# Two-layer block with indexed sparse attention, pooled branch and gated merges

A Trainium2 kernel in Tile, and a series of changes to it. Each change is traced through the code, then its result is given.

The kernel runs two layers over 528 tokens (16 meta tokens and 512 inputs), with weights streamed through `chunk()` and split into high and low float32r parts for three-term matmuls on the tensor engine. Every `group_done()` advances a counter, fires the delayed functions in `pend`, and pumps generators in `fill` at `rate[0]` steps per group, so indexing, top-k selection and attention are interleaved with the dense matmul groups. `topk_steps` marks 128 keys per query in `SC[i]` by 16 rounds of `max` and `match_replace`, then turns the marks into a mask of 0 or `BIG` that `logits` adds to negated logits. The tensor engine follows code order; the other engines are ordered by tracked data dependencies and by slot releases. Large buffers share single slots under tags such as `"C"`, `"D"` and `"Ahi"`, and the rotating tags `"P"`, `"B"`, `"L"` and `"tt"` and the PSUM banks `"d"` and `"a"` have a few slots each; the PSUM bank `"v"` has one.

## The inputs

The reference program's inputs, by name, type and shape:

~~~text
x: float32 [1, 512, 1024]
meta_tokens: float32 [16, 1024]
norm_gain: float32 [2, 1024]
w_in: float32 [2, 1024, 4808]
q_norm_gain: float32 [2, 64]
k_norm_gain: float32 [2, 64]
pool_w: float32 [2, 4, 128, 128]
pool_b: float32 [2, 512]
pool_scale: float32 [2, 512]
w_branch_a: float32 [2, 512, 1024]
w_branch_b: float32 [2, 512, 1024]
w_out: float32 [2, 1024, 1024]
~~~

## The kernel

This version passes the check below.

~~~python
from collections import deque
from contextlib import ExitStack
import concourse.bass as bass
import concourse.tile as tile
from concourse import mybir
from concourse._compat import with_exitstack
F32 = mybir.dt.float32
F32R = mybir.dt.float32r
AF = mybir.ActivationFunctionType
OP = mybir.AluOpType
AX = mybir.AxisListType
def mark(label):
    pass
D = 1024
KT = D // 128
T = 528
NM = 16
NH = 8
HD = 64
EPS = 1e-6
BIG = 1e30
TAKEN = -3e38
IDX_SCALE = (NH ** -0.5) * (HD ** -0.5)
TOK = [(0, 16), (16, 128), (144, 128), (272, 128), (400, 128)]
HB = 272
NCOL = 968
LB = 6
LAG = 2
R_TOPK = 1.25
S_TOPK = 2
R_ATT = 1.05
NK = [144, 272, 400, 528]
KPARTS = [[(0, 272)], [(0, 272)], [(0, 400)], [(0, 272), (272, 256)]]
@with_exitstack
def tile_block(ctx: ExitStack, tc: tile.TileContext, x, meta, w_in, pool_w, w_a, w_b, w_out, rows, hgain, c_tab, out):
    nc = tc.nc
    pe, act, dve, gp = nc.tensor, nc.scalar, nc.vector, nc.gpsimd
    one = ctx.enter_context(tc.tile_pool(name="one", bufs=1))
    wpool = ctx.enter_context(tc.tile_pool(name="wpool", bufs=2))
    tmp = ctx.enter_context(tc.tile_pool(name="tmp", bufs=2))
    psum = ctx.enter_context(tc.tile_pool(name="psum", bufs=4, space=bass.MemoryType.PSUM))
    ctx.enter_context(tc.manual_schedule(engines={mybir.EngineType.PE}))
    def f(ap):
        return ap.bitcast(F32)
    BANKS = {"d": 3, "a": 4, "v": 1}
    def bank(tag, dt=F32):
        return psum.tile([128, 512], dt, tag=tag, name=tag, bufs=BANKS[tag])
    def w_rows(w, c0, cols):
        return w.rearrange("(k p) e -> p k e", p=128)[:, :, c0:c0 + cols]
    chunks = []
    for l in range(2):
        wi = w_rows(w_in[l], 0, w_in.shape[2])
        chunks.append([(wi[:, :, 512:640], 0), (wi[:, :, 2688:2816], 128)])
        order = [2176, 2432, 1664, 1920, 1408, 1152, 0, 640, 896, 256, 3784, 4040, 4296, 4552]
        chunks += [[(wi[:, :, c:c + 256], 0)] for c in order]
        chunks += [[(w_rows(w_b[l], c, 512), 0)] for c in (0, 512)]
        chunks += [[(wi[:, :, c:c + 256], 0)] for c in (2760, 3016, 3272, 3528)]
        chunks += [[(w_rows(w_a[l], c, 512), 0)] for c in (0, 512)]
        chunks += [[(w_rows(w_out[l], c, 256), 0)] for c in (0, 256, 512, 768)]
    W = {"load": 0, "prep": 0, "use": 0}
    raws, ready = {}, {}
    def w_load():
        c = W["load"]
        if c >= len(chunks):
            return
        W["load"] += 1
        kt = chunks[c][0][0].shape[1]
        cols = 2048 // kt
        raws[c] = []
        for s in range(2):
            r = wpool.tile([128, kt // 2, cols], F32, tag="raw", name="raw", bufs=3)
            for src, o in chunks[c]:
                nc.sync.dma_start(r[:, :, o:o + src.shape[2]], src[:, s * kt // 2:(s + 1) * kt // 2, :])
            raws[c].append(r)
    prep_q = deque()
    def w_prep_enqueue():
        c = W["prep"]
        if c >= len(chunks):
            return
        W["prep"] += 1
        kt = chunks[c][0][0].shape[1]
        cols = 2048 // kt
        hi = wpool.tile([128, kt, cols], F32R, tag="whi", name="whi")
        lo = wpool.tile([128, kt, cols], F32R, tag="wlo", name="wlo")
        ready[c] = (hi, lo)
        def step(s):
            r = raws[c][s]
            a, b = s * kt // 2, (s + 1) * kt // 2
            act.copy(hi[:, a:b], r)
            dve.tensor_sub(lo[:, a:b], r, f(hi[:, a:b]))
            if s == 1:
                del raws[c]
                w_load()
        prep_q.append(lambda: step(0))
        prep_q.append(lambda: step(1))
    def flush_prep():
        while prep_q:
            prep_q.popleft()()
    def chunk():
        flush_prep()
        c = W["use"]
        W["use"] += 1
        w = ready.pop(c)
        w_prep_enqueue()
        return w
    pend = deque()
    fill = deque()
    count = [0]
    rate = [1]
    def later(fn, n=2):
        pend.append((count[0] + n, fn))
    def pump(n=1):
        for _ in range(n):
            while fill:
                try:
                    next(fill[0])
                    break
                except StopIteration:
                    fill.popleft()
    credit = [0.0]
    anchors = deque()
    def last_dve():
        for ins in reversed(nc.cur_bb.bb.instructions):
            if ins.engine == mybir.EngineType.DVE:
                return ins
    def group_done():
        count[0] += 1
        anchors.append(last_dve())
        if len(anchors) > LAG + 1:
            anchors.popleft()
        if prep_q:
            prep_q.popleft()()
        due = [p for p in pend if p[0] <= count[0]]
        for p in due:
            pend.remove(p)
        for p in due:
            p[1]()
        credit[0] += rate[0]
        n = int(credit[0])
        credit[0] -= n
        pump(n)
    def flush():
        while pend:
            pend.popleft()[1]()
    def drain():
        while fill:
            pump()
    warm = one.tile([128, 1], F32, name="warm")
    ones = one.tile([128, 1], F32, name="ones")
    dve.memset(ones, 1.0)
    act.activation(warm, ones, AF.Exp)
    consts = one.tile([128, NCOL], F32, name="consts")
    par = one.tile([32, 128], F32, name="par")
    gains = one.tile([128, 2, 2, 64], F32, name="gains")
    xt = one.tile([128, 4, D], F32, tag="C", name="xt")
    mt = one.tile([16, D], F32, tag="Alo", name="mt")
    dma = nc.sync.dma_start
    dma(consts[:, :328], c_tab[:, :328])
    dma(mt, meta)
    dma(xt[:, 0, :], x[0, 0:128, :])
    dma(par, rows)
    dma(xt[:, 1, :], x[0, 128:256, :])
    w_load()
    for t in range(2, 4):
        dma(xt[:, t, :], x[0, t * 128:(t + 1) * 128, :])
    dma(consts[:, 328:], c_tab[:, 328:])
    dma(gains, bass.AP(tensor=hgain.tensor, offset=hgain.offset, ap=[[0, 128], [128, 2], [64, 2], [1, 64]]))
    w_load()
    ident = consts[:, 0:128]
    rect = consts[:, 128:192].rearrange("p (g c) -> p g c", g=4)
    repl = consts[:16, 192:320]
    hmask = consts[:, 320:328]
    ctab = consts[:, 328:648].rearrange("p (t d) -> p t d", t=5)
    stab = consts[:, 648:968].rearrange("p (t d) -> p t d", t=5)
    identr = one.tile([128, 128], F32R, name="identr")
    act.copy(identr, ident)
    mhalf = one.tile([128, 1], F32, name="mhalf")
    dve.memset(mhalf, -0.5)
    parT = one.tile([128, 32], F32, name="parT")
    psc = one.tile([128, 8], F32, name="psc")
    res = one.tile([128, KT, T], F32, name="res")
    KK = one.tile([128, 2, T], F32R, name="KK")
    KI = {}
    V = one.tile([128, 4, 64], F32, name="V")
    VM = one.tile([16, 64], F32, name="VM")
    wab = one.tile([128, 4, NH], F32, name="wab")
    wsg = one.tile([128, 4, NH], F32, name="wsg")
    Cq = one.tile([128, 5, 64], F32, name="Cq")
    Sq = one.tile([128, 5, 64], F32, name="Sq")
    Ck = one.tile([128, 5, 64], F32, name="Ck")
    Sk = one.tile([128, 5, 64], F32, name="Sk")
    BV = one.tile([128, 4, 2, 64], F32, name="BV")
    def small(n, name):
        return tmp.tile([128, n], F32, tag=f"sm{n}", name=name, bufs=6)
    def tables(l):
        gk = tmp.tile([128, 64], F32, tag="gk", name="gk", bufs=1)
        gp.tensor_scalar(gk, gains[:, 1, l], -0.125, None, op0=OP.mult)
        gq = gains[:, 0, l]
        def bc(g):
            return g[:, None, :].to_broadcast([128, 5, 64])
        def sw(g):
            return g.rearrange("p (a d) -> p a d", a=2)[:, None, ::-1, :].to_broadcast([128, 5, 2, 32])
        s4 = stab.rearrange("p t (a d) -> p t a d", a=2)
        for tab, g, w in ((Ck, gk, Sk), (Cq, gq, Sq)):
            gp.tensor_tensor(tab, ctab, bc(g), op=OP.mult)
            gp.tensor_tensor(w.rearrange("p t (a d) -> p t a d", a=2), s4, sw(g), op=OP.mult)
    def inv_rms(o, i, n):
        gp.tensor_scalar(o, i, 1.0 / n, EPS, op0=OP.mult, op1=OP.add)
        gp.tensor_tensor(o, o, mhalf[:o.shape[0], :1].to_broadcast(list(o.shape)), op=OP.pow)
    HT = {}
    def norm_half(l, hf, rstd):
        a, n = (0, HB) if hf == 0 else (HB, T - HB)
        rb = bank("a")
        for t in ((0, 1, 2) if hf == 0 else (3, 4)):
            s, m = TOK[t]
            pe.transpose(rb[:, s - a:s - a + m], rstd[:m, t:t + 1].to_broadcast([m, 128]), ident[:m, :m])
        hi = one.tile([128, KT, n], F32R, tag=f"h{hf}hi", name=f"h{hf}hi")
        lo = one.tile([128, KT, n], F32R, tag=f"h{hf}lo", name=f"h{hf}lo")
        HT[hf] = (hi, lo)
        for k in range(KT):
            t = tmp.tile([128, HB], F32, tag="tt", name="t", bufs=6)
            dve.scalar_tensor_tensor(t[:, :n], res[:, k, a:a + n], parT[:, l * 8 + k:l * 8 + k + 1], rb[:, :n],
                                     op0=OP.mult, op1=OP.mult)
            act.copy(hi[:, k], t[:, :n])
            (gp if k % 2 else dve).tensor_sub(lo[:, k], t[:, :n], f(hi[:, k]))
    def tok_group(t, w):
        s, m = TOK[t]
        hf = 0 if t <= 2 else 1
        o = s - hf * HB
        hi, lo = HT[hf]
        ps = bank("d")
        for k in range(KT):
            for j, (h, ww) in enumerate(((hi, w[0]), (hi, w[1]), (lo, w[0]))):
                pe.matmul(ps[:m, :256], h[:, k, o:o + m], ww[:, k, :], start=k == 0 and j == 0,
                          stop=k == KT - 1 and j == 2)
        return ps
    def dense(w, mt_, hf, o, n, rhs, kt=KT):
        ps = bank("d")
        hi, lo = rhs
        wh, wl = w
        for k in range(kt):
            lh, ll = wh[:, k, mt_ * 128:(mt_ + 1) * 128], wl[:, k, mt_ * 128:(mt_ + 1) * 128]
            for j, (a, b) in enumerate(((lh, hi), (lh, lo), (ll, hi))):
                pe.matmul(ps[:, :n], a, b[:, k, o:o + n], start=k == 0 and j == 0, stop=k == kt - 1 and j == 2)
        return ps
    def swapped(ap, h):
        return ap.rearrange("p (h a d) -> p h a d", h=h, a=2)[:, :, ::-1, :]
    def kv_post(l, t, ps):
        s, m = TOK[t]
        p2 = ps[:m, :256].rearrange("p (g c) -> p g c", g=2)[:, :, 0:64]
        sq = tmp.tile([128, 64], F32, tag="tt", name="sq", bufs=6)
        ss = small(1, "ss")
        act.activation(sq[:m], ps[:m, 0:64], AF.Square, accum_out=ss[:m])
        rk = small(1, "rk")
        inv_rms(rk[:m], ss[:m], HD)
        t1 = tmp.tile([128, HB], F32, tag="tt", name="t1", bufs=6)
        t2 = tmp.tile([128, HB], F32, tag="tt", name="t2", bufs=6)
        v1 = t1[:m, :128].rearrange("p (g d) -> p g d", g=2)
        for g, (C, S) in enumerate(((Ck, Sk), (ctab, stab))):
            dve.tensor_tensor(v1[:, g], p2[:, g], C[:m, t], op=OP.mult)
            dve.tensor_tensor(t2[:m, 64 * g:64 * g + 64].rearrange("p (a d) -> p a d", a=2),
                              p2[:, g].rearrange("p (a d) -> p a d", a=2)[:, ::-1, :],
                              S[:m, t].rearrange("p (a d) -> p a d", a=2), op=OP.mult)
        if t:
            act.activation(V[:, t - 1, :], ps[:, 64:128], AF.Copy, scale=0.5)
            act.activation(wab[:, t - 1], ps[:, 192:200], AF.Abs, scale=IDX_SCALE)
            act.activation(wsg[:, t - 1], ps[:, 192:200], AF.Sign)
        else:
            act.activation(VM, ps[:m, 64:128], AF.Copy, scale=0.5)
            def meta_values():
                rp = bank("a")
                pe.matmul(rp[:, :64], repl, VM, start=True, stop=True)
                for h in range(NH):
                    dve.tensor_scalar(BV[:, h // 2, h % 2, :], rp[:, :64], hmask[:, h:h + 1], None, op0=OP.mult)
            later(meta_values, 3)
        dve.tensor_add(t1[:m, :128], t1[:m, :128], t2[:m, :128])
        dve.tensor_scalar(t1[:m, :64], t1[:m, :64], rk[:m], None, op0=OP.mult)
        ks = tmp.tile([128, 4, 128], F32R, tag="P", name="ks", bufs=3)
        k4 = ks[:m].rearrange("p (g a) (b d) -> p g a b d", g=2, b=2)
        b1 = v1[:, :, None, :].to_broadcast([m, 2, 2, 64])
        act.copy(k4[:, :, 0], b1)
        dve.tensor_sub(k4[:, :, 1], b1, f(k4[:, :, 0]))
        def trans():
            tp = bank("a", F32R)
            for j in range(4):
                pe.transpose(tp[:, j * 128:j * 128 + m], ks[:m, j, :], identr[:m, :m])
            t4 = f(tp).rearrange("p (g j c) -> p g j c", g=2, j=2)
            act.copy(KK[:, :, s:s + m], t4[:, 0, :, :m])
            act.copy(KI[0][:, :, s:s + m], t4[:, 1, :, :m])
        later(trans, 4)
    def q_post(t, ps, normed, dst):
        s, m = TOK[t]
        p3 = ps[:m, :256].rearrange("p (h d) -> p h d", h=4)
        t1 = tmp.tile([128, HB], F32, tag="tt", name="t1", bufs=6)
        t2 = tmp.tile([128, HB], F32, tag="tt", name="t2", bufs=6)
        v1 = t1[:m, :256].rearrange("p (h d) -> p h d", h=4)
        if normed:
            sq = tmp.tile([128, HB], F32, tag="tt", name="sq", bufs=6)
            act.activation(sq[:m, :256], ps[:m, :256], AF.Square)
            ss = small(4, "ss4")
            dve.tensor_reduce(ss[:m], sq[:m, :256].rearrange("p (h d) -> p h d", h=4), axis=AX.X, op=OP.add)
            rq = small(4, "rq")
            inv_rms(rq[:m], ss[:m], HD)
            C, S = Cq[:m, t], Sq[:m, t]
        else:
            C, S = ctab[:m, t], stab[:m, t]
        dve.tensor_tensor(v1, p3, C[:, None, :].to_broadcast([m, 4, 64]), op=OP.mult)
        dve.tensor_tensor(t2[:m, :256].rearrange("p (h a d) -> p h a d", h=4, a=2), swapped(ps[:m, :256], 4),
                          S.rearrange("p (a d) -> p a d", a=2)[:, None, :, :].to_broadcast([m, 4, 2, 32]), op=OP.mult)
        gp.tensor_tensor(t1[:m, :256], t1[:m, :256], t2[:m, :256], op=OP.add)
        if normed:
            dve.tensor_tensor(v1, v1, rq[:m, :, None].to_broadcast([m, 4, 64]), op=OP.mult)
        qs = tmp.tile([128, 4, 128], F32R, tag="P", name="qs", bufs=3)
        act.copy(qs[:m, :, 0:64], v1)
        dve.tensor_sub(qs[:m, :, 64:128], v1, f(qs[:m, :, 0:64]))
        def trans():
            tp = bank("a", F32R)
            for h in range(4):
                pe.transpose(tp[:, h * 128:h * 128 + m], qs[:m, h, :], identr[:m, :m])
            act.copy(dst, f(tp).rearrange("p (h c) -> p h c", h=4)[:, :, :m])
        later(trans, 4)
    SC = {}
    def index_steps(i, g, qS):
        n = NK[i]
        for hh in range(4):
            h = 4 * g + hh
            r = tmp.tile([128, 544], F32, tag="L", name="r", bufs=LB)
            for o, w in KPARTS[i]:
                ps = bank("a")
                pe.matmul(ps[:, :w], qS[:, hh, :], KI[0][:, 0, o:o + w], start=True, stop=False)
                pe.matmul(ps[:, :w], qS[:, hh, :], KI[0][:, 1, o:o + w], start=False, stop=True)
                e = min(w, n - o)
                act.activation(r[:, o:o + e], ps[:, :e], AF.Relu, scale=wab[:, i, h:h + 1])
            if h == 0:
                SC[i] = tmp.tile([128, n], F32, tag=f"sc{i}", name=f"sc{i}", bufs=1)
                dve.tensor_scalar(SC[i], r[:, :n], wsg[:, i, 0:1], 0.0, op0=OP.mult, op1=OP.add)
            else:
                dve.scalar_tensor_tensor(SC[i], r[:, :n], wsg[:, i, h:h + 1], SC[i], op0=OP.mult, op1=OP.add)
            yield
        if g == 1:
            dve.memset(SC[i][0:64, n - 64:n], -BIG)
    def topk_steps(tiles):
        for rnd in range(16):
            m8 = {}
            for i in tiles:
                m8[i] = small(8, "m8")
                with tc.issue_after(anchors[0]):
                    dve.max(m8[i], SC[i])
            yield
            for i in tiles:
                with tc.issue_after(anchors[0]):
                    dve.match_replace(SC[i], m8[i], SC[i], TAKEN)
            yield
        for i in tiles:
            n = NK[i]
            dve.tensor_scalar(SC[i], SC[i], TAKEN, BIG, op0=OP.not_equal, op1=OP.mult)
            if i == 0:
                dve.memset(SC[0][0:64, n - 64:n], BIG)
        yield
    QS = {}
    SIL = {}
    split_q = []
    def attention(ensure):
        st, pvs, pms = {}, {}, {}
        def logits(u):
            i, j = divmod(u, 4)
            n = NK[i]
            mn, sm, rs = small(2, "mn"), small(2, "sm"), small(2, "rs")
            if j == 0:
                ensure(i)
                pms[i] = tmp.tile([128, NH, 16], F32, tag="pm", name="pm")
            L = []
            for hh in range(2):
                h = 2 * j + hh
                qS = QS[i, h // 4][:, h % 4, :]
                lt = tmp.tile([128, 544], F32, tag="L", name="lt", bufs=LB)
                L.append(lt)
                for pi, (o, w) in enumerate(KPARTS[i]):
                    ps = bank("a")
                    pe.matmul(ps[:, :w], qS, KK[:, 0, o:o + w], start=True, stop=False)
                    pe.matmul(ps[:, :w], qS, KK[:, 1, o:o + w], start=False, stop=True)
                    e = min(w, n - o)
                    dve.tensor_tensor_reduce(lt[:, o:o + e], ps[:, :e], SC[i][:, o:o + e], 1.0,
                                             3e38 if pi == 0 else mn[:, hh:hh + 1], op0=OP.add, op1=OP.min,
                                             accum_out=mn[:, hh:hh + 1])
                act.activation(lt[:, :n], lt[:, :n], AF.Exp, scale=-1.0, bias=mn[:, hh:hh + 1],
                               accum_out=sm[:, hh:hh + 1])
            dve.reciprocal(rs, sm)
            for hh in range(2):
                act.activation(L[hh][:, 16:n], L[hh][:, 16:n], AF.Copy, scale=rs[:, hh:hh + 1])
                dve.tensor_scalar(pms[i][:, 2 * j + hh, :], L[hh][:, 0:16], rs[:, hh:hh + 1], None, op0=OP.mult)
            st[u] = L
        def turn(u):
            i = u // 4
            L = st[u]
            pts = []
            for b0 in range(1, i + 2, 2):
                bs = [b for b in (b0, b0 + 1) if b <= i + 1]
                tp = bank("a")
                for x_, b in enumerate(bs):
                    for p in range(2):
                        c = (2 * x_ + p) * 128
                        pe.transpose(tp[:, c:c + 128], L[p][:, TOK[b][0]:TOK[b][0] + 128], ident)
                pt = tmp.tile([128, 4, 128], F32, tag="P", name="pt", bufs=3)
                act.copy(pt[:, :2 * len(bs)], tp[:, :256 * len(bs)].rearrange("p (a c) -> p a c", c=128))
                pts.append((bs, pt))
            st[u] = pts
        def values(u):
            i, j = divmod(u, 4)
            if j == 0:
                pvs[i] = bank("v")
            for bs, pt in st.pop(u):
                for x_, b in enumerate(bs):
                    for p in range(2):
                        pe.matmul(pvs[i][64 * p:64 * p + 64, j * 128:(j + 1) * 128], V[:, b - 1, :],
                                  pt[:, 2 * x_ + p, :], start=j == 0 and b == 1, stop=False, skip_group_check=True)
        def meta_turn(i):
            tp = bank("a")
            pe.transpose(tp[:, :128], pms[i].rearrange("p h c -> p (h c)"), ident)
            pt = tmp.tile([128, 128], F32, tag="ptm", name="ptm", bufs=1)
            act.copy(pt, tp[:, :128])
            pms[i] = pt
        def meta_values(i):
            for j in range(4):
                pe.matmul(pvs[i][:, j * 128:(j + 1) * 128], BV[:, j].rearrange("p a d -> p (a d)"), pms[i],
                          start=False, stop=True, skip_group_check=True)
            s = TOK[i + 1][0]
            dst = SIL["a"][:, :, s:s + 128]
            dve.tensor_tensor(dst, pvs[i].rearrange("p (a c) -> p a c", a=4), dst, op=OP.mult)
            split_q.append((s, 128))
        for u in range(-2, 17):
            if u + 2 < 16:
                logits(u + 2)
            if u >= 1:
                values(u - 1)
                if u % 4 == 0:
                    meta_values(u // 4 - 1)
            yield
            if 0 <= u < 16:
                turn(u)
                if u % 4 == 3:
                    meta_turn(u // 4)
            yield
    def meta_attn(qm):
        ps = bank("a")
        q = qm.rearrange("p h c -> p (h c)")
        pe.matmul(ps[:, :16], q, KK[:, 0, 0:16], start=True, stop=False)
        pe.matmul(ps[:, :16], q, KK[:, 1, 0:16], start=False, stop=True)
        mn, sm = small(1, "mmn"), small(1, "msm")
        lt = tmp.tile([128, 544], F32, tag="L", name="lt", bufs=LB)
        dve.tensor_reduce(mn, ps[:, :16], axis=AX.X, op=OP.min)
        act.activation(lt[:, :16], ps[:, :16], AF.Exp, scale=-1.0, bias=mn, accum_out=sm)
        yield
        rs = small(1, "mrs")
        dve.reciprocal(rs, sm)
        dve.tensor_scalar(lt[:, :16], lt[:, :16], rs, None, op0=OP.mult)
        yield
        tp = bank("a")
        pe.transpose(tp[:16, :128], lt[:, :16], ident)
        pt = tmp.tile([128, 4, 2, 16], F32, tag="P", name="pt", bufs=3)
        dve.tensor_copy(pt[:16], tp[:16, :128].rearrange("p (a b c) -> p a b c", a=4, b=2))
        yield
        pv = bank("v")
        for p in range(2):
            pe.matmul(pv[64 * p:64 * p + 64, :64], VM, pt[:16, :, p, :], start=True, stop=True)
        dst = SIL["a"][:, :, 0:16]
        dve.tensor_tensor(dst, pv[:, :64].rearrange("p (a c) -> p a c", a=4), dst, op=OP.mult)
        split_q.append((0, 16))
        yield
    ss0 = one.tile([128, 5], F32, name="ss0")
    rstd = one.tile([128, 5], F32, name="rstd0")
    dve.memset(ss0, 1.0)
    junk = one.tile([128, D], F32, tag="Ahi", name="junk")
    junk2 = one.tile([128, D], F32, tag="D", name="junk2")
    def x_half(hf):
        a, n = (0, HB) if hf == 0 else (HB, T - HB)
        ts_ = (0, 1, 2) if hf == 0 else (3, 4)
        for t in ts_:
            s, m = TOK[t]
            src = mt if t == 0 else xt[:, t - 1, :]
            if t:
                act.activation(junk[:m], src, AF.Square, accum_out=ss0[:m, t:t + 1])
            else:
                dve.scalar_tensor_tensor(junk2[:m], src, 1.0, src, op0=OP.mult, op1=OP.mult,
                                         accum_out=ss0[:m, t:t + 1])
        c = slice(0, 3) if hf == 0 else slice(3, 5)
        inv_rms(rstd[:, c], ss0[:, c], D)
        for k in range(KT):
            tp = bank("d" if k % 2 else "a")
            for t in ts_:
                s, m = TOK[t]
                src = mt if t == 0 else xt[:, t - 1, :]
                pe.transpose(tp[:, s - a:s - a + m], src[:, k * 128:(k + 1) * 128], ident[:m, :m])
            (act.copy if k % 2 else dve.tensor_copy)(res[:, k, a:a + n], tp[:, :n])
    mark("start")
    tp = bank("a")
    pe.transpose(tp[:, :32], par, ident[:32, :32])
    dve.tensor_copy(parT, tp[:, :32])
    dve.tensor_scalar(psc, parT[:, 24:32], 0.5, None, op0=OP.mult)
    w_prep_enqueue()
    x_half(0)
    flush_prep()
    norm_half(0, 0, rstd)
    def second_half():
        x_half(1)
        tables(0)
        norm_half(0, 1, rstd)
    hooks = {2: second_half}
    for l in range(2):
        full = [(0, 0, HB, 0), (1, HB, T - HB, 0)]
        halves = full if l == 0 else [(0, 16, HB - 16, 16), (1, HB, T - HB, 0)]
        mark(f"{l}kv")
        wk = chunk()
        flush_prep()
        w = chunk()
        KI[0] = one.tile([128, 2, T], F32R, tag="C", name="KI")
        rate[0] = 3
        held = []
        def index_queries(t, g, w):
            qi = tmp.tile([128, 4, 128], F32R, tag="B", name="qi", bufs=9)
            q_post(t, tok_group(t, w), False, qi)
            later(lambda: fill.append(index_steps(t - 1, g, qi)), 5)
        for e, (what, t) in enumerate((("k", 0), ("k", 1), ("k", 2), ("q", 1), ("q", 2), ("k", 3), ("k", 4),
                                       ("q", 3), ("q", 4))):
            if e in hooks:
                hooks[e]()
            if what == "k":
                held.append((t, tok_group(t, wk)))
                if l or t >= 2:
                    for tt, ps in held:
                        kv_post(l, tt, ps)
                    held.clear()
            else:
                index_queries(t, 0, w)
            group_done()
        mark(f"{l}qidx")
        w = chunk()
        for t in range(1, 5):
            index_queries(t, 1, w)
            group_done()
        if l == 0:
            qm = one.tile([128, NH, 16], F32R, name="qm")
        def queries(g):
            mark(f"{l}q")
            w = chunk()
            for t in range(0 if l == 0 else 1, 5):
                if t == 0:
                    dst = qm[:, 4 * g:4 * g + 4, :]
                else:
                    dst = QS[t - 1, g] = tmp.tile([128, 4, 128], F32R, tag="B", name="qq", bufs=9)
                q_post(t, tok_group(t, w), True, dst)
                group_done()
        mark(f"{l}gate_b")
        sb = one.tile([128, 4, T], F32, tag="D", name="silb")
        for c in range(2):
            w = chunk()
            for mi in range(2):
                j = 2 * c + mi
                for hf, a, n, o in halves:
                    ps = dense(w, mi, hf, o, n, HT[hf])
                    th = tmp.tile([128, HB], F32, tag="tt", name="th", bufs=6)
                    act.activation(th[:, :n], ps[:, :n], AF.Tanh, scale=0.5)
                    dve.scalar_tensor_tensor(sb[:, j, a:a + n], th[:, :n], 1.0, ps[:, :n], op0=OP.add, op1=OP.mult)
                    group_done()
        mark(f"{l}u_b")
        pw = one.tile([128, 4, 128], F32, tag="pw", name="pw")
        nc.sync.dma_start(pw, pool_w[l].rearrange("g c d -> c g d"))
        mhi = one.tile([128, 4, T], F32R, tag="Ahi", name="mhi")
        mlo = one.tile([128, 4, T], F32R, tag="Alo", name="mlo")
        def mix(j, u, pj, l=l, pw=pw, sb=sb, mhi=mhi, mlo=mlo, halves=halves):
            for hf, a, n, o in halves:
                ps = bank("a")
                pe.matmul(ps[:, :n], pw[:, j, :], pj[:, 16 + a:16 + a + n], start=True, stop=True)
                b = parT[:, 16 + 4 * l + j:17 + 4 * l + j]
                s = psc[:, 4 * l + j:4 * l + j + 1]
                d = sb[:, j, a:a + n]
                dve.scalar_tensor_tensor(d, ps[:, :n], b, d, op0=OP.add, op1=OP.mult)
                act.activation(mhi[:, j, a:a + n], d, AF.Copy, scale=s)
                dve.scalar_tensor_tensor(mlo[:, j, a:a + n], d, s, f(mhi[:, j, a:a + n]), op0=OP.mult,
                                         op1=OP.subtract)
        drain()
        rate[0] = R_TOPK
        fill.append(topk_steps([0, 1]))
        fill.append(topk_steps([2, 3]))
        for c in (1, 0):
            w = chunk()
            for mi in (1, 0):
                j = 2 * c + mi
                u = tmp.tile([128, 544], F32, tag="L", name="u", bufs=LB)
                gp.memset(u[:, 0:16], 0.0)
                for hf, a, n, o in full:
                    ps = dense(w, mi, hf, o, n, HT[hf])
                    act.copy(u[:, 16 + a:16 + a + n], ps[:, :n])
                    group_done()
                cur, spare = u, None
                for e in range(j + 1):
                    d = 1 << e
                    lo_ = 2 * d - 1
                    nxt = spare if spare is not None else tmp.tile([128, 544], F32, tag="L", name="us", bufs=LB)
                    gp.tensor_tensor(nxt[:, lo_:544], cur[:, lo_:544], cur[:, lo_ - d:544 - d], op=OP.add)
                    spare = cur if cur is not u else None
                    cur = nxt
                wnd = float(2 << j)
                gp.tensor_tensor(cur[:, 16:32], cur[:, 16:32], rect[:, j, :], op=OP.mult)
                dve.scalar_tensor_tensor(cur[:, 16:544], cur[:, 16:544], 1.0 / wnd, u[:, 16:544], op0=OP.mult,
                                         op1=OP.subtract)
                later(lambda j=j, u=u, cur=cur: mix(j, u, cur), 4)
        queries(0)
        mark(f"{l}gate_a")
        sa = one.tile([128, 4, T], F32, tag="D", name="sila")
        SIL["a"] = sa
        for c in range(2):
            w = chunk()
            for mi in range(2):
                j = 2 * c + mi
                for hf, a, n, o in halves:
                    ps = dense(w, mi, hf, o, n, HT[hf])
                    th = tmp.tile([128, HB], F32, tag="tt", name="th", bufs=6)
                    act.activation(th[:, :n], ps[:, :n], AF.Tanh, scale=0.5)
                    dve.scalar_tensor_tensor(sa[:, j, a:a + n], th[:, :n], 1.0, ps[:, :n], op0=OP.add, op1=OP.mult)
                    group_done()
        queries(1)
        if l == 0:
            tables(1)
        mark(f"{l}mergeb")
        zb = one.tile([128, KT, T], F32, tag="C", name="zb")
        ta = {}
        def merge(w, j0, dst):
            for mi in range(2):
                j = j0 + mi
                if dst is None:
                    ta[j] = tmp.tile([128, T], F32, tag="B", name="ta", bufs=9)
                for hf, a, n, o in halves:
                    ps = dense(w, mi, hf, o, n, HT[hf])
                    act.activation(ta[j][:, a:a + n] if dst is None else dst[:, j, a:a + n], ps[:, :n], AF.Tanh,
                                   scale=0.5)
                    group_done()
        w = chunk()
        merge(w, 0, zb)
        sel = list(fill)
        fill.clear()
        def both():
            def select(n):
                while n and sel:
                    try:
                        next(sel[0])
                        n -= 1
                    except StopIteration:
                        sel.pop(0)
            if l == 0:
                yield from meta_attn(qm)
            part = 0.0
            def ensure(i):
                while len(sel) > (1 if i < 2 else 0):
                    select(1)
            for _ in attention(ensure):
                part += S_TOPK
                select(int(part))
                part -= int(part)
                yield
        fill.append(both())
        rate[0] = R_ATT
        for c in range(1, 4):
            merge(chunk(), 2 * c, zb)
        for c in range(2):
            w = chunk()
            for mi in range(4):
                j = 4 * c + mi
                for hf, a, n, o in halves:
                    ps = dense(w, mi, hf, a, n, (mhi, mlo), kt=4)
                    d = zb[:, j, a:a + n]
                    dve.scalar_tensor_tensor(d, d, 1.0, ps[:, :n], op0=OP.add, op1=OP.mult)
                    if hf:
                        group_done()
        ahi = one.tile([128, 4, T], F32R, tag="Ahi", name="ahi")
        alo = one.tile([128, 4, T], F32R, tag="Alo", name="alo")
        def splits():
            while split_q:
                a, n = split_q.pop(0)
                act.copy(ahi[:, :, a:a + n], sa[:, :, a:a + n])
                dve.tensor_sub(alo[:, :, a:a + n], sa[:, :, a:a + n], f(ahi[:, :, a:a + n]))
        mark(f"{l}mergea")
        for c in range(4):
            merge(chunk(), 2 * c, None)
            splits()
        drain()
        splits()
        mark(f"{l}y_a")
        Z = {}
        for hf, a, n, o in halves:
            nn = HB if hf == 0 else T - HB
            Z[hf] = (one.tile([128, KT, nn], F32R, tag=f"h{hf}hi", name=f"z{hf}hi"),
                     one.tile([128, KT, nn], F32R, tag=f"h{hf}lo", name=f"z{hf}lo"))
        for c in range(2):
            w = chunk()
            for mi in range(4):
                j = 4 * c + mi
                for hf, a, n, o in halves:
                    ps = dense(w, mi, hf, a, n, (ahi, alo), kt=4)
                    d = ta[j][:, a:a + n]
                    dve.scalar_tensor_tensor(d, d, 1.0, ps[:, :n], op0=OP.add, op1=OP.mult)
                    dve.tensor_add(d, d, zb[:, j, a:a + n])
                    act.copy(Z[hf][0][:, j, o:o + n], d)
                    gp.tensor_sub(Z[hf][1][:, j, o:o + n], d, f(Z[hf][0][:, j, o:o + n]))
                    if hf:
                        group_done()
        mark(f"{l}w_out")
        if l == 0:
            sq = tmp.tile([128, 544], F32, tag="L", name="sqs", bufs=LB)
            rstd = one.tile([128, 5], F32, name="rstd1")
            mm = one.tile([128, 5], F32, name="msq")
            dve.memset(mm, 1.0)
            def out_group(w, mi, j, halves):
                for hf, a, n, o in halves:
                    ps = dense(w, mi, hf, o, n, Z[hf])
                    d = res[:, j, a:a + n]
                    dve.scalar_tensor_tensor(d, ps[:, :n], 0.5, d, op0=OP.mult, op1=OP.add)
                    if j == 0:
                        act.activation(sq[:, a:a + n], d, AF.Square)
                    else:
                        t = tmp.tile([128, HB], F32, tag="tt", name="tq", bufs=6)
                        act.activation(t[:, :n], d, AF.Square)
                        gp.tensor_tensor(sq[:, a:a + n], sq[:, a:a + n], t[:, :n], op=OP.add)
                    group_done()
            def stats(hf):
                sp = bank("a")
                for t in ((0, 1, 2) if hf == 0 else (3, 4)):
                    s, m = TOK[t]
                    pe.matmul(sp[:m, t:t + 1], sq[:, s:s + m], ones, start=True, stop=True)
                    dve.tensor_copy(mm[:m, t:t + 1], sp[:m, t:t + 1])
                c = slice(0, 3) if hf == 0 else slice(3, 5)
                inv_rms(rstd[:, c], mm[:, c], D)
            for c in range(2):
                w = chunk()
                for mi in range(2):
                    out_group(w, mi, 2 * c + mi, halves)
            w2 = chunk()
            flush_prep()
            w3 = chunk()
            for hs in (halves[:1], halves[1:]):
                for c, w in ((2, w2), (3, w3)):
                    for mi in range(2):
                        out_group(w, mi, 2 * c + mi, hs)
                if hs[0][0] == 0:
                    later(lambda: stats(0), 1)
                    later(lambda: norm_half(1, 0, rstd), 2)
            hooks = {1: lambda: stats(1), 2: lambda: norm_half(1, 1, rstd)}
        else:
            for c in range(4):
                w = chunk()
                for t in range(1, 5):
                    s, m = TOK[t]
                    hf = 0 if t <= 2 else 1
                    o = s - hf * HB
                    tp = bank("a")
                    for b in range(2):
                        pe.transpose(tp[:, b * 128:(b + 1) * 128], res[:, 2 * c + b, s:s + 128], ident)
                    rt = tmp.tile([128, HB], F32, tag="tt", name="rt", bufs=6)
                    act.copy(rt[:, :256], tp[:, :256])
                    hi, lo = Z[hf]
                    ps = bank("d")
                    for k in range(KT):
                        for jj, (h, ww) in enumerate(((hi, w[0]), (hi, w[1]), (lo, w[0]))):
                            pe.matmul(ps[:, :256], h[:, k, o:o + m], ww[:, k, :], start=k == 0 and jj == 0,
                                      stop=k == KT - 1 and jj == 2)
                    ot = tmp.tile([128, HB], F32, tag="tt", name="ot", bufs=6)
                    dve.scalar_tensor_tensor(ot[:, :256], ps[:, :256], 0.5, rt[:, :256], op0=OP.mult, op1=OP.add)
                    nc.sync.dma_start(out[0, s - 16:s + 112, c * 256:(c + 1) * 256], ot[:, :256])
                    group_done()
_INS = ['x', 'meta_tokens', 'w_in', 'pool_w', 'w_branch_a', 'w_branch_b', 'w_out']
_OUT = (1, 512, 1024)
_INV_FREQ = [
    0x3f800000, 0x3f3ff911, 0x3f0ff59a, 0x3ed7e89b, 0x3ea1e89b, 0x3e72d423, 0x3e361887, 0x3e088d77,
    0x3dcccccd, 0x3d99940d, 0x3d6655c2, 0x3d2cba15, 0x3d0186e3, 0x3cc2434f, 0x3c91ad39, 0x3c5a7bf2,
    0x3c23d70a, 0x3bf5b9b0, 0x3bb8449c, 0x3b8a2e77, 0x3b4f3e38, 0x3b1b690d, 0x3ae91528, 0x3aaec98e,
    0x3a83126f, 0x3a44948c, 0x3a136a16, 0x39dd1725, 0x39a5cb60, 0x3978a815, 0x393a7753, 0x390bd472]
def _tables():
    import numpy as np
    inv = np.array(_INV_FREQ, np.uint32).view(np.float32)
    ang = (np.arange(T, dtype=np.float32)[:, None] * inv[None, :]).astype(np.float64)
    cos, sin = np.cos(ang), np.sin(ang)
    c = np.concatenate([cos, cos], axis=1)
    s = np.concatenate([-sin, sin], axis=1)
    tab = np.zeros((128, NCOL), np.float32)
    tab[:, :128] = np.eye(128)
    for g in range(4):
        w = 2 << g
        tab[:, 128 + 16 * g:144 + 16 * g] = w / np.minimum(np.arange(1, 17), w)
    tab[:16, 192:320] = np.tile(np.eye(16), (1, 8))
    tab[:, 320:328] = np.repeat(np.eye(8), 16, axis=0)
    for t, (a, n) in enumerate(TOK):
        tab[:n, 328 + 64 * t:392 + 64 * t] = c[a:a + n]
        tab[:n, 648 + 64 * t:712 + 64 * t] = s[a:a + n]
    return tab
def kernel(**inputs):
    import numpy as np
    import concourse.bacc as bacc
    from concourse.bass_utils import run_bass_kernel_spmd
    nc = bacc.Bacc("TRN2", target_bir_lowering=False, num_devices=1)
    arrays, args = {}, []
    given = [(name, np.ascontiguousarray(inputs[name])) for name in _INS]
    rows = [np.asarray(inputs[n]).reshape(-1, 128) for n in ('norm_gain', 'pool_b', 'pool_scale')]
    heads = [np.asarray(inputs[n]).reshape(-1) for n in ('q_norm_gain', 'k_norm_gain')]
    given += [("rows", np.concatenate(rows)), ("head_gains", np.concatenate(heads)), ("tables", _tables())]
    for name, a in given:
        arrays[f"in_{name}_dram"] = a
        args.append(nc.dram_tensor(f"in_{name}_dram", a.shape, mybir.dt.from_np(a.dtype), kind="ExternalInput").ap())
    args.append(nc.dram_tensor("out_0_dram", _OUT, F32, kind="ExternalOutput").ap())
    with tile.TileContext(nc) as tc:
        tile_block(tc, *args)
    r = run_bass_kernel_spmd(nc, [arrays], core_ids=[0])
    return r.results[0]["out_0_dram"]
~~~

## The check

Each version is built for the chip and then run in the instruction-level simulator with its race detector on. The run must end, and the outputs must be finite and agree with the reference within bounds. A version can fail by a data race (a PSUM bank conflict among them), a semaphore race, a deadlock, NaN or inf, wrong values, a read of memory that it has not written, or a refusal by the build. The simulator fills memory that was never written with NaN and refuses most reads of bytes that still belong to an earlier tile. Tile gives a tile its slot at its first write; tiles of one tag take their slots in the order in which the code first writes them, while other ready work may be reordered; a deadlock over slots is found when the kernel is built.

## Change 1, to the kernel above

~~~diff
--- before.py
+++ after.py
@@ -525,11 +525,7 @@
             if e in hooks:
                 hooks[e]()
             if what == "k":
-                held.append((t, tok_group(t, wk)))
-                if l or t >= 2:
-                    for tt, ps in held:
-                        kv_post(l, tt, ps)
-                    held.clear()
+                kv_post(l, t, tok_group(t, wk))
             else:
                 index_queries(t, 0, w)
             group_done()
~~~

The change calls `kv_post` for every key tile right after its `tok_group`, instead of collecting the first tiles of layer 0 in `held` until the third. Two things are to be checked: whether `xt` has had its last read in `x_half(1)` before `trans` first writes `KI[0]` under tag `"C"`, and whether `Ck` and `Sk` hold the output of `tables(0)` at every `kv_post` that reads them.

`second_half` is hooked at `e == 2` and calls `x_half(1)`, which makes the last reads of `xt`. With the change `kv_post` for `t = 0` runs at `e == 0`, where `count[0]` is 0, so `later(trans, 4)` is due at 4. That count is reached in the `group_done()` closing `e == 3`. `KI[0]`, the next tile of tag `"C"`, is first written there, after `xt` has been read, so this place holds.

The first writers of `Ck` and `Sk` in the code are the `gp.tensor_tensor` calls of `tables(0)`, and `tables(0)` is called inside `second_half`, at `e == 2`. `kv_post` now runs at `e == 0` and `e == 1`, and its loop starts with `C = Ck` in `dve.tensor_tensor(v1[:, g], p2[:, g], C[:m, t], op=OP.mult)`.

A read is ordered only after writes that precede it in the code, and none precedes this one. The multiply therefore reads 16 rows of `Ck[:, 0]` that nothing has filled; `Sk` has the same fault one instruction later. On a chip the keys of tokens 0 to 143 would be built from leftover bytes.

Verdict: it reads memory that it has not written, or goes out of bounds.

Result: the version read memory that it had not written, or went out of bounds.

~~~text
RuntimeError: Attempt to read data for sbuf tensor Ck_111 (id: 29) accessed memory that's uninitialized
~~~

## Change 2, to the kernel above

~~~diff
--- before.py
+++ after.py
@@ -25,9 +25,9 @@
 HB = 272
 NCOL = 968
 LB = 6
-LAG = 2
+LAG = 1
 R_TOPK = 1.25
-S_TOPK = 2
+S_TOPK = 1
 R_ATT = 1.05
 NK = [144, 272, 400, 528]
 KPARTS = [[(0, 272)], [(0, 272)], [(0, 400)], [(0, 272), (272, 256)]]
@@ -360,14 +360,13 @@
     QS = {}
     SIL = {}
     split_q = []
-    def attention(ensure):
+    def attention():
         st, pvs, pms = {}, {}, {}
         def logits(u):
             i, j = divmod(u, 4)
             n = NK[i]
             mn, sm, rs = small(2, "mn"), small(2, "sm"), small(2, "rs")
             if j == 0:
-                ensure(i)
                 pms[i] = tmp.tile([128, NH, 16], F32, tag="pm", name="pm")
             L = []
             for hh in range(2):
@@ -640,23 +639,18 @@
         sel = list(fill)
         fill.clear()
         def both():
-            def select(n):
-                while n and sel:
-                    try:
-                        next(sel[0])
-                        n -= 1
-                    except StopIteration:
-                        sel.pop(0)
+            att = attention()
             if l == 0:
                 yield from meta_attn(qm)
-            part = 0.0
-            def ensure(i):
-                while len(sel) > (1 if i < 2 else 0):
-                    select(1)
-            for _ in attention(ensure):
-                part += S_TOPK
-                select(int(part))
-                part -= int(part)
+            todo = sel
+            for _ in att:
+                for _ in range(S_TOPK):
+                    while todo:
+                        try:
+                            next(todo[0])
+                            break
+                        except StopIteration:
+                            todo.pop(0)
                 yield
         fill.append(both())
         rate[0] = R_ATT
~~~

The change sets `LAG` and `S_TOPK` to 1, drops `ensure` from `attention`, and advances the leftover `topk_steps` by one step per attention step. Two things are to be checked: whether `SC[0]` and `SC[1]` are final when `logits(0)` is issued, and whether the remaining `topk_steps` have finished `SC[2]` and `SC[3]` before `logits(8)` and `logits(12)` read them.

`topk_steps` yields 33 times: two per round for 16 rounds, then once after the `tensor_scalar` that makes the mask. From `fill.append(topk_steps([0, 1]))` to `sel = list(fill)` layer 0 closes 8+5+8+5+4 = 30 groups and layer 1 closes 28. At `R_TOPK = 1.25` that is 37 and 35 steps, so `SC[0]` and `SC[1]` are final at `logits(0)`, with 4 and 2 steps of the second generator done.

`logits(8)` is issued in the loop pass `u == 6`, after eight passes of two yields each. One step follows each yield, so 16 more have run: 20 of 33 in layer 0 and 18 in layer 1. `logits(12)` comes after 24, at 28 and 26 of 33.

At `logits(8)` `SC[2]` holds raw scores, with `TAKEN` in the places of ten rounds in layer 0 and nine in layer 1. Adding -3e38 swallows the logits; the minimum is -3e38, so every taken key gets exp(0) = 1 and every other key 0. The two heads of `logits(8)` average the 80 or 72 keys taken so far with equal weight instead of attending over 128.

Verdict: it gives wrong values.

Result: the version gave wrong values.

~~~text
output 0 (1, 512, 1024): relative error 2.724e-01 (under 2e-2 is asked for); farthest at (0, 345, 638): -0.1580423265695572 for -2.29341721534729
~~~

## Change 3, to the kernel above

~~~diff
--- before.py
+++ after.py
@@ -25,9 +25,9 @@
 HB = 272
 NCOL = 968
 LB = 6
-LAG = 2
+LAG = 1
 R_TOPK = 1.25
-S_TOPK = 2
+S_TOPK = 1
 R_ATT = 1.05
 NK = [144, 272, 400, 528]
 KPARTS = [[(0, 272)], [(0, 272)], [(0, 400)], [(0, 272), (272, 256)]]
@@ -650,10 +650,7 @@
             if l == 0:
                 yield from meta_attn(qm)
             part = 0.0
-            def ensure(i):
-                while len(sel) > (1 if i < 2 else 0):
-                    select(1)
-            for _ in attention(ensure):
+            for _ in attention(lambda i: select(-1) if i == 2 else None):
                 part += S_TOPK
                 select(int(part))
                 part -= int(part)
~~~

The change sets `LAG` and `S_TOPK` to 1 and replaces `ensure` by a lambda that calls `select(-1)` only when `i == 2`. Two things are to be checked: whether `select(-1)` ends with `sel` empty and `SC[2]` and `SC[3]` final, and whether the steps pumped at `R_TOPK` finish `SC[0]` and `SC[1]` before `logits(0)` in both layers.

`select(n)` loops on `while n and sel:` and lowers `n` after each successful `next`. From -1 it goes to -2, -3 and on, never reaching 0, so only an empty `sel` ends the loop. At `logits(8)` 16 attention yields have each brought one step, and `SC[2]` and `SC[3]` stand at 20 of 33 steps in layer 0 and 18 in layer 1. The call issues the remaining 13 or 15, including the closing `tensor_scalar`, and pops the generator. It stands before the `tensor_tensor_reduce` that reads `SC[2]`, and the tracked write orders that read.

For `i` of 0 and 1 the lambda does nothing. Between the two `fill.append(topk_steps(...))` calls and `sel = list(fill)` there are 30 groups in layer 0 and 28 in layer 1, which at 1.25 give 37 and 35 steps. The first generator needs 33, so `SC[0]` and `SC[1]` are final in both layers.

`LAG = 1` makes `anchors[0]` the vector instruction of the preceding group, still one that stands earlier in the code.

Verdict: it passes the check.

Result: the version passed the check.

## Change 4, on top of change 3

~~~diff
--- before.py
+++ after.py
@@ -287,7 +287,7 @@
             t4 = f(tp).rearrange("p (g j c) -> p g j c", g=2, j=2)
             act.copy(KK[:, :, s:s + m], t4[:, 0, :, :m])
             act.copy(KI[0][:, :, s:s + m], t4[:, 1, :, :m])
-        later(trans, 4)
+        later(trans)
     def q_post(t, ps, normed, dst):
         s, m = TOK[t]
         p3 = ps[:m, :256].rearrange("p (h d) -> p h d", h=4)
@@ -318,7 +318,7 @@
             for h in range(4):
                 pe.transpose(tp[:, h * 128:h * 128 + m], qs[:m, h, :], identr[:m, :m])
             act.copy(dst, f(tp).rearrange("p (h c) -> p h c", h=4)[:, :, :m])
-        later(trans, 4)
+        later(trans)
     SC = {}
     def index_steps(i, g, qS):
         n = NK[i]
~~~

The change shortens the delay of `trans` in `kv_post` and `q_post` from four finished groups to the default two. Two things are to be checked: whether the three `"P"` slots and the `"a"` banks are released in an order that the in-order PE stream can follow, and whether `KI[0]` is first written after the last read of `xt` and before `index_steps` reads it.

In layer 0 `kv_post` for `t` = 0, 1, 2 runs at `e == 2` with `count[0]` at 2 and fills the three `"P"` slots. Their `trans` are due at 4, in the `group_done()` closing `e == 3`. The fourth tile, `qs` of that group, waits for the first `ks`; its transposes follow `tok_group` in the PE stream and need nothing from `qs`. From there each group writes one `"P"` tile and its `trans` comes one group later, so the slot it needs is already read. Each `trans` takes one of four `"a"` banks, which its own `act.copy` calls free.

`KI[0]` is first written at count 4, while `x_half(1)` made the last reads of `xt` at `e == 2`. In layer 1 tag `"C"` was last held by `zb`, read for the last time in the y_a loop.

`index_steps` joins `fill` five groups after its query, at 8 for the first, which reads columns 0 to 271, copied at 4. Tiles 3 and 4 are copied at 7 and 8, and their readers join at 12 and 13.

Verdict: it passes the check.

Result: the version passed the check.

## Change 5, to the kernel above

~~~diff
--- before.py
+++ after.py
@@ -25,10 +25,10 @@
 HB = 272
 NCOL = 968
 LB = 6
-LAG = 2
-R_TOPK = 1.25
+LAG = 1
+R_TOPK = 1.0
 S_TOPK = 2
-R_ATT = 1.05
+R_ATT = 1.15
 NK = [144, 272, 400, 528]
 KPARTS = [[(0, 272)], [(0, 272)], [(0, 400)], [(0, 272), (272, 256)]]
 @with_exitstack
~~~

The change sets `LAG` to 1, lowers `R_TOPK` to 1.0 and raises `R_ATT` to 1.15. Two things are to be checked: whether `ensure` completes any `topk_steps` still in `sel` before `logits` reads the matching `SC[i]`, and whether at the new rates `attention` releases the `"B"` slots of `QS` early enough for the `ta` tiles that `merge` writes.

At `R_TOPK = 1.0` the 30 groups of layer 0 and the 28 of layer 1 leave the first `topk_steps` short of its 33 steps, so `sel` holds two generators. `ensure(0)` is called in `logits(0)` before any matmul and loops `while len(sel) > 1`, which runs the first generator to its end and pops it. `SC[0]` and `SC[1]` are final there. `ensure(2)` loops until `sel` is empty, so `SC[2]` and `SC[3]` are final before `logits(8)` reads.

Tag `"B"` has nine slots, and `ta[1]` to `ta[7]` come nine tiles after `QS[0,0]`, `QS[1,0]`, `QS[2,0]`, `QS[3,0]`, `QS[0,1]`, `QS[1,1]` and `QS[2,1]`. Before `ta[j]` is written, 12+8+2j groups have pumped at 1.15. In layer 0, after four yields of `meta_attn`, `logits(u)` is step 2u+5.

The tightest is `ta[7]`, which needs seven of the eight `QS` tiles released: 34 groups give 39 steps, and the seventh release follows the last read of `QS[3,0]`, in `logits(13)`, step 31. `ta[3]` has 29 steps against 15. Layer 1 needs four steps fewer. `LAG = 1` still anchors on an earlier instruction.

Verdict: it passes the check.

Result: the version passed the check.

## Change 6, to the kernel above

~~~diff
--- before.py
+++ after.py
@@ -367,7 +367,6 @@
             n = NK[i]
             mn, sm, rs = small(2, "mn"), small(2, "sm"), small(2, "rs")
             if j == 0:
-                ensure(i)
                 pms[i] = tmp.tile([128, NH, 16], F32, tag="pm", name="pm")
             L = []
             for hh in range(2):
~~~

The change removes the call `ensure(i)` from `logits`, so `topk_steps` advance only through `pump` and the `S_TOPK` steps after each attention step. Two things are to be checked: whether `SC[0]` and `SC[1]` are final before `logits(0)` in both layers, and whether the steps counted up to `logits(8)` complete `SC[2]` and `SC[3]` in both layers.

`topk_steps` needs 33 steps, the last of which issues the mask-making `tensor_scalar`. Between the two `fill.append(topk_steps(...))` calls and `sel = list(fill)` layer 0 closes 8+5+8+5+4 = 30 groups, and layer 1, whose `queries` skip `t = 0`, closes 28. `R_TOPK = 1.25` turns them into 37 and 35 steps. The first generator is complete in both layers, and `SC[0]` and `SC[1]` are final before `both()` is even appended.

The second generator enters `sel` with 4 steps done in layer 0 and 2 in layer 1. `attention` yields twice per pass, starting at `u = -2`, and `logits(8)` opens the pass `u == 6`, after 16 yields. Each yield adds `S_TOPK = 2` to `part` and runs `select(2)`, which makes 32 steps available.

4 + 32 = 36 and 2 + 32 = 34 both cover 33. The generator is exhausted before `logits(8)` reads `SC[2]` and before `logits(12)` reads `SC[3]`; the reads follow those writes in the code and are ordered by the tracked dependency.

Verdict: it passes the check.

Result: the version passed the check.

## Change 7, on top of change 5

~~~diff
--- before.py
+++ after.py
@@ -650,10 +650,7 @@
             if l == 0:
                 yield from meta_attn(qm)
             part = 0.0
-            def ensure(i):
-                while len(sel) > (1 if i < 2 else 0):
-                    select(1)
-            for _ in attention(ensure):
+            for _ in attention(lambda i: select(-1) if i == 2 else None):
                 part += S_TOPK
                 select(int(part))
                 part -= int(part)
~~~

The change replaces `ensure` by a lambda that calls `select(-1)` when `i == 2` and does nothing for other tiles. Two things are to be checked: whether `select(-1)` runs `sel` to its end so that `SC[2]` and `SC[3]` are final at `logits(8)`, and whether the steps pumped at `R_TOPK` leave `SC[0]` and `SC[1]` final before `logits(0)` and `logits(4)`.

`select(-1)` lowers `n` from -1 and never reaches 0, so `while n and sel:` ends only when `sel` is empty. At `logits(8)` 16 attention yields have run 32 selected steps; the call issues what is left of both generators' 66, and `SC[2]` and `SC[3]` are final there.

For `i == 0` the lambda returns without a step. `R_TOPK` is 1.0 in the version it starts from, so the 8+5+8+5+4 = 30 groups of layer 0 pump 30 steps, where the first `topk_steps` needs 33. `logits(0)` is issued by the first `next` of `attention`, before any `select`. Missing are the sixteenth round, the `tensor_scalar` that makes the mask, and the `memset` of `BIG` into `SC[0][0:64, n - 64:n]`. Layer 1 has only 28 groups.

`logits(0)` therefore adds raw scores and `TAKEN` to the logits. The minimum is -3e38, every taken column gets exp(0) = 1 and the rest 0, and rows 0 to 63 lack their block mask. `SC[1]` is complete by `logits(4)`, after 16 selected steps, but the first query tile attends wrongly.

Verdict: it gives wrong values.

Result: the version gave wrong values.

~~~text
output 0 (1, 512, 1024): relative error 1.850e-01 (under 2e-2 is asked for); farthest at (0, 60, 179): 0.10361555218696594 for -1.5330007076263428
~~~
